# Two-layer trunk: latent and differential attention, gated mixing, gated feed-forward

A Trainium2 kernel in raw Bass, and a series of changes to it. Each change is traced through the code, then its result is given.

The kernel runs DEPTH = 2 layers over 272 tokens, each with eight MLA heads, four differential heads, sigmoid-gated mixing and a gated feed-forward, with a norm before and after the mixing part and the feed-forward. `sp` streams packed weights into the ring `w_raw`; `act` and `dve` split each slot into `w_hi` and `w_lo`, and `pe` forms each weight product as hi·hi, hi·lo and lo·hi into PSUM banks 0 to 3. Norm sums go through `act` (`root`), `dve` (`recip`) and `pe` (`spread`), which broadcasts the reciprocal across partitions in PSUM. `pool` adds squares, rotary parts and mixed outputs. Every engine has its own program, and counting semaphores such as `pe_done`, `tile_free`, `sig_ready` and `rope_in` order one engine against another or an engine against its own earlier writes.

## The inputs

The reference program's inputs, by name, type and shape:

~~~text
x: float32 [1, 256, 1024]
meta_tokens: float32 [16, 1024]
norm_mix_pre: float32 [2, 1024]
norm_mix_post: float32 [2, 1024]
norm_ffn_pre: float32 [2, 1024]
norm_ffn_post: float32 [2, 1024]
w_in: float32 [2, 1024, 4256]
mla_q_norm: float32 [2, 384]
mla_kv_norm: float32 [2, 256]
mla_w_uq: float32 [2, 384, 768]
mla_w_ukv: float32 [2, 256, 1024]
w_o_mla: float32 [2, 512, 1024]
diff_lambda: float32 [2, 4, 64]
diff_subln: float32 [2, 128]
w_o_diff: float32 [2, 512, 1024]
w_out: float32 [2, 1024, 1024]
w_gate_up: float32 [2, 1024, 5632]
w_down: float32 [2, 2816, 1024]
~~~

## The kernel

This version passes the check below. Parts that the changes do not touch are left out, as marked.

~~~python
import concourse.bass as bass
from concourse import mybir
from contextlib import ExitStack
import math
import numpy as np
P = 128
D_MODEL, SEQ, DEPTH, N_META = 1024, 256, 2, 16
TOK = SEQ + N_META
MLA_HEADS, NOPE, ROPE, MLA_V = 8, 64, 32, 64
Q_RANK, KV_RANK = 384, 256
DIFF_HEADS, DIFF_DH = 4, 64
DIFF_ROPE = DIFF_DH // 4
D_FF = -(-(8 * D_MODEL) // (3 * 256)) * 256
THETA, EPS = 500000.0, 1e-6
MLA_SCALE = 1.0 / math.sqrt(NOPE + ROPE)
DIFF_SCALE = 1.0 / math.sqrt(DIFF_DH)
LAM_INIT = [0.8 - 0.6 * math.exp(-0.3 * l) for l in range(DEPTH)]
MASKED = -1e30
KC = D_MODEL // P
QC, KVC = Q_RANK // P, KV_RANK // P
FC = D_FF // P
HW = NOPE + ROPE
DOWN_SPLIT = (6, 6, 5, 5)
SLOT = 8 * P
RING, RAW, AHEAD, BANKS = 8, 4, 6, 4
HI_AHEAD = AHEAD + 1
CH = [(0, 16), (16, 144), (144, 272)]
KEYS = [(0, 128), (128, 256), (256, 272)]
B0, B1, A0, A1 = 0, 272, 272, 416
HEAD_SUMS = 448
UNITS = DIFF_HEADS + MLA_HEADS
MAPS = 2 * DIFF_HEADS + MLA_HEADS
def first_map(u):
    return 2 * u if u < DIFF_HEADS else u + DIFF_HEADS
def token_chunks(t0):
    return [c for c in CH if c[0] >= t0]
NORMS = 7
PRE_MIX, NQ, NKV, NDIFF, POST_MIX, PRE_FFN, POST_FFN = range(NORMS)
PE_ADDS = {PRE_MIX, POST_MIX, PRE_FFN, POST_FFN}
LAST_NORM = NORMS * DEPTH - 1
CHUNKS = {PRE_MIX: KC, NQ: QC, NKV: KVC, POST_MIX: KC, PRE_FFN: KC, POST_FFN: KC}
ENDS = {"lat": [1] * 6, "dq": [1] * 4, "dk": [1] * 4, "dv": [1] * 4, "uq": [2, 2, 2], "ukv": [4, 4],
        "gate": [1] * 16, "oa": [2] * 4, "ob": [2] * 4, "out": [1] * 8, "gu": [1] * (2 * FC),
        "down": [0, 0, 0, 1] * KC}
TURNS = [("uq", 0), ("dv", 0), ("uq", 1), ("dv", 1), ("uq", 2), ("dv", 2), ("ukv", 0), ("dv", 3), ("ukv", 1)]
O_DQ = Q_RANK + KV_RANK + ROPE
O_DK = O_DQ + DIFF_HEADS * 2 * DIFF_DH
O_DV = O_DK + DIFF_HEADS * 2 * DIFF_DH
O_G = O_DV + DIFF_HEADS * 2 * DIFF_DH
G_MIXPRE, G_MIXPOST, G_FFNPRE, G_FFNPOST, G_Q, G_KV, G_SUB = 0, 8, 16, 24, 32, 35, 37
GAINS = 38
C_ID, C_MASK, C_MASKM, C_COSD, C_SIND, C_COSM, C_SINM = 0, 128, 256, 512, 784, 1056, 1328
C_ALL = 1600
class Plan:
    def __init__(self):
# ... lines 56 to 75 left out
        for l in range(DEPTH):
            for k in range(NORMS):
                if k in CHUNKS:
                    K = l * NORMS + k
# ... lines 80 to 87 left out
def build_trunk(nc: bass.Bass, xT, weights, gains, lam_in, consts, outT):
    f32, f32r, bf16 = mybir.dt.float32, mybir.dt.float32r, mybir.dt.bfloat16
    ALU, ACT, AX = mybir.AluOpType, mybir.ActivationFunctionType, mybir.AxisListType
    plan = Plan()
    ctx = ExitStack()
    with ctx:
        base = -(-nc.sbuf_base // 32) * 32
        def place(at, tensors):
            made = []
            for name, shape, dt in tensors:
                size = int(np.prod(shape[1:])) * (2 if dt == bf16 else 4)
                made.append(nc.alloc_sbuf_tensor_at(name, shape, dt, offset=at))
                at += -(-size // 32) * 32
            return made, at
# ... lines 102 to 159 left out
        ps = [ctx.enter_context(nc.psum_tensor(f"bank{i}", [P, 512], f32)) for i in range(8)]
        def sem(name):
            return ctx.enter_context(nc.semaphore(name))
# ... lines 163 to 173 left out
        r_ready, h_hi, h_lo = sem("r_ready"), sem("h_hi_ready"), sem("h_lo_ready")
        lat_ready_hi, lat_ready_lo = sem("lat_hi_ready"), sem("lat_lo_ready")
        rope_in, rope_done, kr_ready, k_copied, q_placed = (sem(n) for n in ("rope_in", "rope_done", "kr_ready", "k_copied", "q_placed"))
        v_ready, v_copied = sem("v_ready"), sem("v_copied")
        meta_half, meta_scores, meta_shift, meta_exp, meta_probs, meta_pt, meta_copied = (sem(n) for n in ("meta_half", "meta_scores", "meta_shift", "meta_exp", "meta_probs", "meta_pt", "meta_copied"))
        scores_ready, negmax_ready, exp_ready, probs_ready = (sem(n) for n in ("scores_ready", "negmax_ready", "exp_ready", "probs_ready"))
        pt_ready, pt_copied, pv_ready, out_hi, out_copied = (sem(n) for n in ("pt_ready", "pt_copied", "pv_ready", "out_hi", "out_copied"))
        od_squared, od_ready, od_hi_ready, od_lo_ready = sem("od_squared"), sem("od_ready"), sem("od_hi_ready"), sem("od_lo_ready")
        sig_ready, mix_ready, mix_hi, mix_lo = sem("sig_ready"), sem("mix_ready"), sem("mix_hi"), sem("mix_lo")
        silu_done, ff_prod, ff_hi_ready, ff_lo_ready = sem("silu_done"), sem("ff_prod"), sem("ff_hi_ready"), sem("ff_lo_ready")
        block = ctx.enter_context(nc.Block())
        def T0(l):
            return 0 if l < DEPTH - 1 else N_META
        def boundary_from(b):
            return N_META if b >= 2 * DEPTH - 1 else 0
        @block.sync
        def _(sp):
            def load(n, width, i=None, per=0):
                m = n if i is None else n + per * i
                if n >= RAW:
                    sp.wait_ge(lo_ready, m - RAW + 1)
                src = weights[bass.ds(m * P, P), 0:width] if i is not None else weights[m * P:(m + 1) * P, 0:width]
                sp.dma_start(w_raw[:, n % RAW, 0:width], src).then_inc(raw_in[n % RAW], 16)
            xc = xT.rearrange("p (k t) -> p k t", k=KC)
            sp.dma_start(gain[:, :, :], gains.rearrange("p (l g) -> p l g", l=DEPTH)).then_inc(gain_in, 16)
            two = weights[0:2 * P, :].rearrange("(s p) c -> p s c", s=2)
            for q in range(4):
                sp.dma_start(r[:, 2 * q:2 * q + 2, :], xc[:, 2 * q:2 * q + 2, :]).then_inc(x_in[q], 16)
                if q in (0, 2):
                    at = q * SLOT // 4
                    sp.dma_start(w_raw[:, 0:2, at:at + SLOT // 2], two[:, :, at:at + SLOT // 2]).then_inc(half_in[q // 2], 16)
            sp.dma_start(cst[:, 0:P], consts[:, 0:P]).then_inc(id_in, 16)
            load(2, SLOT)
            load(3, SLOT)
            load(4, SLOT)
            sp.dma_start(cst[:, P:], consts[:, 512:C_ALL]).then_inc(tables_in, 16)
            load(5, SLOT)
            sp.dma_start(stage, consts[:, P:512 + P].rearrange("p (a b) -> p a b", a=2)[:, :, 0:256]).then_inc(mask_in, 16)
            sp.dma_start(lam_raw, lam_in).then_inc(mask_in, 16)
            first = 6
            for l in range(DEPTH):
                d0 = plan.slot[l, "down", 0]
                whole = (d0 - first) // RING
                with sp.Fori(0, whole) as i:
                    for j in range(RING):
                        load(first + j, SLOT, i, RING)
                for n in range(first + whole * RING, d0):
                    load(n, SLOT)
                with sp.Fori(0, KC // 2) as i:
                    for j in range(RING):
                        load(d0 + j, DOWN_SPLIT[j % 4] * P, i, RING)
                first = d0 + 4 * KC
            out = outT.rearrange("p (k t) -> p k t", k=KC)
            for c in range(0, KC, 2):
                sp.wait_ge(r_ready, KC * (2 * DEPTH - 1) + c // 2 + 1)
                sp.dma_start(out[:, c:c + 2, :], r[:, c:c + 2, N_META:TOK]).then_inc(out_done, 16)
            sp.wait_ge(out_done, 16 * KC // 2)
        @block.scalar
        def _(act):
            def split(n, i=None, per=0):
                if n >= plan.slots:
                    return
                u, v = (0, 0) if i is None else (per * i, 4 * per * i)
                act.wait_ge(raw_in[n % RAW], 16 * (n // RAW + (n % RAW >= 2)) + v)
                if n >= RING:
                    act.wait_ge(pe_done, plan.slot_done[n - RING] + u)
                act.activation(w_hi[:, n % RING, :], w_raw[:, n % RAW, :], ACT.Copy).then_inc(hi_ready, 1)
            def square(K, c, src, t0):
                if c == 0:
# ... lines 243 to 245 left out
                else:
                    if plan.sq_free[K, c]:
                        how, value = plan.sq_free[K, c]
                        act.wait_ge(sq_added if how == "add" else norm_sum, value)
                    dst = sq[:, plan.sq_place[K, c], t0:]
                act.activation(dst, src, ACT.Square).then_inc(sq_ready, 1)
            def root(K, bank, width, t0, heads=1, col=0):
                act.wait_ge(norm_sum, K + 1)
                if K >= 2:
                    act.wait_ge(norm_rec, K - 1)
                n = heads * len(token_chunks(t0))
                act.activation(std[K % 2][:, 0:n], ps[bank][:, col:col + n], ACT.Sqrt, bias=eps, scale=1.0 / width).then_inc(norm_std, 1)
            def boundary(b, K, g, l):
                t0 = boundary_from(b)
                for c in range(KC):
                    act.wait_ge(r_ready, KC * (b - 1) + c + 1)
                    act.activation(hh[:, c, t0:], r[:, c, t0:], ACT.Copy, scale=gain[:, l, g + c:g + c + 1]).then_inc(h_hi, 1)
                    square(K, c, r[:, c, t0:], t0)
# ... lines 264 to 266 left out
            def first_hi(*chunks):
                for c in chunks:
                    act.wait_ge(x_in[c // 2], 16)
                    act.activation(hh[:, c, :], r[:, c, :], ACT.Copy, scale=gain[:, 0, G_MIXPRE + c:G_MIXPRE + c + 1]).then_inc(h_hi, 1)
            def quarter_split(q):
                act.wait_ge(half_in[q // 2], 16)
                cols = slice(q * SLOT // 4, (q + 1) * SLOT // 4)
                act.activation(w_hi[:, 0:2, cols], w_raw[:, 0:2, cols], ACT.Copy).then_inc(hi_ready if q == 3 else quarter_hi, 2 if q == 3 else 1)
            def first_squares(*chunks):
                for c in chunks:
                    square(0, c, r[:, c, :], 0)
# ... lines 278 to 291 left out
            for l in range(DEPTH):
                t0, K0 = T0(l), NORMS * l
                S = lambda name, i=0: plan.slot[l, name, i]
                TL = lambda name, i=0: plan.tile[l, name, i]
# ... lines 296 to 350 left out
                def hi_out(u):
                    if u < DIFF_HEADS:
                        return
                    h = u - DIFF_HEADS
                    o = 64 * (h % 2)
                    act.wait_ge(pv_ready, UNITS * l + u + 1)
                    act.activation(am_hi[o:o + 64, h // 2, t0:], ps[7][o:o + 64, t0:TOK], ACT.Copy).then_inc(out_hi, 1)
                def pt_evac(u):
                    act.wait_ge(pt_ready, UNITS * l + u + 1)
                    b = u % 2
                    act.activation(pt_edge[:, b, :], ps[6][0:16, 384:416], ACT.Copy)
                    act.activation(pt[:, b, :], ps[6][:, 0:384], ACT.Copy).then_inc(pt_copied, 1)
                for i in range(16):
                    u = i - 4
# ... lines 365 to 371 left out
                            act.activation(pm[:, 1, 128:256], pm[:, 0, 128:256], ACT.Exp, scale=DIFF_SCALE).then_inc(meta_exp, 1)
                        continue
                    exps(u)
                    if u >= 1:
                        hi_out(u - 1)
                    split(S("gate") + i + HI_AHEAD)
                    if u == 0 and l == 0:
                        act.wait_ge(meta_pt, 1)
                        act.activation(ptm[:, :, :], ps[7][0:16, 256:256 + 16 * UNITS].rearrange("p (a b) -> p a b", a=UNITS), ACT.Copy).then_inc(meta_copied, 1)
                    pt_evac(u)
                    if u == 5:
                        act.wait_ge(out_copied, UNITS * l + 4)
                        act.activation(b_t[:, :, t0:], od[:, :, t0:], ACT.Square).then_inc(od_squared, 1)
                hi_out(UNITS - 1)
                K = K0 + NDIFF
                root(K, 6, 2 * DIFF_DH, t0, DIFF_HEADS, HEAD_SUMS)
                for half in range(2):
                    act.wait_ge(tile_free, TL("gate") + 8 * half + 8)
                    act.activation(gates[:, 8 * half:8 * half + 8, t0:], gates[:, 8 * half:8 * half + 8, t0:], ACT.Sigmoid).then_inc(sig_ready, 1)
                    split(S("oa") + half + HI_AHEAD)
                for i in range(2, 4):
                    split(S("oa") + i + HI_AHEAD)
                    for d in range(2 * i - 4, 2 * i - 2):
                        act.wait_ge(od_ready, DIFF_HEADS * l + d + 1)
                        act.activation(od_hi[:, d, t0:], od[:, d, t0:], ACT.Copy, scale=gsub[:, l:l + 1]).then_inc(od_hi_ready, 1)
                def square_tile(K, t, m):
                    if m == KC - 2:
                        act.activation(idle_act, eps, ACT.Sqrt)
                    if m < KC - 1 and K != LAST_NORM:
                        act.wait_ge(tile_free, t + 1)
                        square(K, m, y[:, m, t0:], t0)
                    else:
                        act.wait_ge(pe_done, plan.tile_done[t])
                        square(K, m, ps[t % BANKS][:, t0:TOK], t0)
                def mix_split(m):
                    act.wait_ge(mix_ready, KC * l + m + 1)
                    act.activation(hh[:, m, t0:], gates[:, 8 + m, t0:], ACT.Copy).then_inc(mix_hi, 1)
                for i in range(4):
                    split(S("ob") + i + HI_AHEAD)
# ... lines 411 to 418 left out
                def pair(j, i=None, first=False):
# ... lines 420 to 423 left out
                    J = FC * l + j
                    split(s + HI_AHEAD, i, per)
                    if not first:
                        hi_ff(j - 1, i)
                    act.wait_ge(tile_free, t + 1 + o)
                    if J >= 2:
                        act.wait_ge(ff_prod, J - 1 + p)
                    act.activation(sbuf_[:, j % 2, t0:], gbuf[:, j % 2, t0:], ACT.Silu).then_inc(silu_done, 1)
                    split(s + 1 + HI_AHEAD, i, per)
                def hi_ff(j, i=None):
                    p = 0 if i is None else 4 * i
                    act.wait_ge(ff_prod, FC * l + j + 1 + p)
                    dst = ff_hi[:, j, t0:] if i is None else ff_hi[:, bass.ds(4 * i + j, 1), t0:]
                    src = pbuf[:, j % 2, t0:] if i is None else pbuf[:, j % 2:j % 2 + 1, t0:]
                    act.activation(dst, src, ACT.Copy).then_inc(ff_hi_ready, 1)
                pair(0, first=True)
                pair(1)
# ... lines 441 to 443 left out
                hi_ff(21)
                TD, SD = TL("down"), S("down")
                for m in range(KC):
                    for j in range(4):
                        split(SD + 4 * m + j + HI_AHEAD)
                    square_tile(K0 + POST_FFN, TD + m, m)
                root(K0 + POST_FFN, 7, D_MODEL, t0)
                if l < DEPTH - 1:
                    boundary(2 * l + 2, K0 + NORMS + PRE_MIX, G_MIXPRE, l + 1)
        @block.gpsimd
        def _(pool):
            def sum_squares(K, t0):
                for c in range(1, CHUNKS[K % NORMS] - (K % NORMS in PE_ADDS)):
                    pool.wait_ge(sq_ready, plan.sq0[K] + c + 1)
                    if c > 1:
                        pool.wait_ge(sq_added, plan.add0[K] + c - 1)
                    pool.tensor_tensor(acc[:, K % 2, t0:], acc[:, K % 2, t0:], sq[:, plan.sq_place[K, c], t0:], ALU.add).then_inc(sq_added, 1)
            def rope_add(l, i, dst, src):
                if i == 0:
                    pool.wait_ge(sq_added, plan.add0[NORMS * l + NKV] + KVC - 1)
                else:
                    pool.wait_ge(rope_done, 4 * l + i)
                pool.wait_ge(rope_in, 4 * l + i + 1)
                pool.tensor_tensor(dst, dst, src, ALU.add).then_inc(rope_done, 1)
            sum_squares(0, 0)
            for l in range(DEPTH):
                t0, K0 = T0(l), NORMS * l
                sum_squares(K0 + NQ, t0)
                sum_squares(K0 + NKV, 0)
                rope_add(l, 0, krope[64:96, :], b_t[64:96, 0, :])
                rope_add(l, 1, dqk[:, 0:4, t0:], rot["dq"][:, :, t0:])
                rope_add(l, 2, dqk[:, 4:8, :], rot["dk"])
                rope_add(l, 3, q_rot[:, :, t0:], rot["uq"][:, :, t0:])
                pool.wait_ge(rope_done, 4 * (l + 1))
                for m in range(KC):
                    pool.wait_ge(tile_free, plan.tile[l, "ob", m] + 1)
                    pool.tensor_tensor(gates[:, 8 + m, t0:], gates[:, 8 + m, t0:], gates[:, m, t0:], ALU.add).then_inc(mix_ready, 1)
                sum_squares(K0 + POST_MIX, t0)
                sum_squares(K0 + PRE_FFN, t0)
                def product(j, i=None):
                    o = 0 if i is None else RING * i
                    p = 0 if i is None else 4 * i
                    J = FC * l + j
                    pool.wait_ge(silu_done, J + 1 + p)
                    pool.wait_ge(tile_free, plan.tile[l, "gu", 0] + 2 * j + 2 + o)
                    if J >= 2:
                        pool.wait_ge(ff_lo_ready, J - 1 + p)
                    pool.tensor_tensor(pbuf[:, j % 2, t0:], sbuf_[:, j % 2, t0:], ubuf[:, j % 2, t0:], ALU.mult).then_inc(ff_prod, 1)
                product(0)
                product(1)
                with pool.Fori(0, 5) as i:
                    for j in range(2, 6):
                        product(j, i)
                sum_squares(K0 + POST_FFN, t0)
                if l < DEPTH - 1:
                    sum_squares(K0 + NORMS + PRE_MIX, 0)
        @block.vector
        def _(dve):
            steps = [0]
            def step(ins):
                steps[0] += 1
                ins.then_inc(dve_step, 1)
                return steps[0]
            def after(v):
                dve.wait_ge(dve_step, v)
            def split(n, i=None, per=0):
                if n >= plan.slots:
                    return
                u = 0 if i is None else per * i
                dve.wait_ge(hi_ready, n + 1 + u)
                dve.tensor_tensor(w_lo[:, n % RING, :], w_raw[:, n % RAW, :], w_hi[:, n % RING, :].bitcast(f32),
                                  ALU.subtract).then_inc(lo_ready, 1)
            def recip(K, t0, heads=1):
                n = heads * len(token_chunks(t0))
                dve.wait_ge(norm_std, K + 1)
                if K >= 2:
                    dve.wait_ge(norm_bc, K - 1)
                dve.reciprocal(rec[K % 2][:, 0:n], std[K % 2][:, 0:n]).then_inc(norm_rec, 1)
            def take(K, bank, dst, t0):
                dve.wait_ge(norm_bc, K + 1)
                dve.tensor_copy(dst[:, t0:], ps[bank][:, 64 + t0:64 + TOK]).then_inc(norm_ready, 1)
            def evac(t, dst, factor, rows=slice(0, P), t0=0):
                dve.wait_ge(pe_done, plan.tile_done[t])
                dve.tensor_tensor(dst, ps[t % BANKS][rows, t0:TOK], factor, ALU.mult).then_inc(tile_free, 1)
            def lo_part(b, c, g, l, t0):
                dve.wait_ge(h_hi, KC * b + c + 1)
                dve.scalar_tensor_tensor(out=hl[:, c, t0:], in0=r[:, c, t0:], scalar=gain[:, l, g + c:g + c + 1],
                                         in1=hh[:, c, t0:].bitcast(f32), op0=ALU.mult, op1=ALU.subtract).then_inc(h_lo, 1)
            def residual(b, K, gp, lp, t0):
                for c in range(KC):
                    if c:
                        dve.wait_ge(r_ready, KC * (b - 1) + c)
                    ins = dve.scalar_tensor_tensor(out=tres[:, t0:], in0=y[:, c, t0:], scalar=gain[:, lp, gp + c:gp + c + 1],
                                                   in1=ps[7][:, 64 + t0:64 + TOK], op0=ALU.mult, op1=ALU.mult)
                    if c < KC - 1:
                        after(step(ins))
                    else:
                        ins.then_inc(norm_ready, 1)
                        dve.wait_ge(norm_ready, K + 1)
                    dve.tensor_tensor(r[:, c, t0:], r[:, c, t0:], tres[:, t0:], ALU.add).then_inc(r_ready, 1)
                    if c:
                        lo_part(b, c - 1, *nxt(b), t0)
                lo_part(b, KC - 1, *nxt(b), t0)
            def nxt(b):
                return (G_FFNPRE, b // 2) if b % 2 else (G_MIXPRE, b // 2)
# ... lines 549 to 552 left out
            def quarter_split(q):
                dve.wait_ge(hi_ready if q == 3 else quarter_hi, 2 if q == 3 else q + 1)
                cols = slice(q * SLOT // 4, (q + 1) * SLOT // 4)
                dve.tensor_tensor(w_lo[:, 0:2, cols], w_raw[:, 0:2, cols], w_hi[:, 0:2, cols].bitcast(f32),
                                  ALU.subtract).then_inc(lo_ready if q == 3 else quarter_lo, 2 if q == 3 else 1)
# ... lines 558 to 579 left out
            def lambdas():
                dve.wait_ge(lam_exp, 1)
                for l in range(DEPTH):
                    v = step(dve.tensor_tensor(neglam[:, l:l + 1], lam_e[:, 2 * l + 1:2 * l + 2], lam_e[:, 2 * l:2 * l + 1], ALU.subtract))
                    after(v)
                    step(dve.tensor_scalar(neglam[:, l:l + 1], neglam[:, l:l + 1], LAM_INIT[l], None, ALU.subtract))
                    step(dve.tensor_scalar(gsub[:, l:l + 1], gain[:, l, G_SUB:G_SUB + 1], 1.0 - LAM_INIT[l], None, ALU.mult))
                after(steps[0])
                dve.memset(idle, 0.0).then_inc(const_ready, 1)
            for l in range(DEPTH):
                t0, K0 = T0(l), NORMS * l
                S = lambda name, i=0: plan.slot[l, name, i]
                TL = lambda name, i=0: plan.tile[l, name, i]
# ... lines 593 to 597 left out
                def rotary_factors():
                    for dst, tab in ((rc_d, cos_d), (rs_d, sin_d)):
                        step(dve.tensor_tensor(dst[:, :], rstd_h[:, :], tab, ALU.mult))
                    for dst, tab in ((rc_q, cos_m), (rs_q, sin_m)):
                        v = step(dve.tensor_tensor(dst[64:96, :], rstd_h[64:96, :], tab[64:96, :], ALU.mult))
                    after(v)
                for i in range(5):
                    c0 = t0 if i < QC else 0
                    if i >= 2 or l:
                        K = K0 + NQ if i < QC else K0 + NKV
# ... lines 608 to 613 left out
                    dve.scalar_tensor_tensor(out=lat_lo[:, i, c0:], in0=lat[:, i % 2, c0:], scalar=gain[:, l, G_Q + i:G_Q + i + 1],
                                             in1=lat_hi[:, i, c0:].bitcast(f32), op0=ALU.mult, op1=ALU.subtract).then_inc(lat_ready_lo, 1)
                    if i == 3 and l == 0:
                        lambda_sums()
# ... lines 618 to 623 left out
                swap_d = [(i + 8) % 16 if i < 16 else i for i in range(32)]
                dve.wait_ge(pe_done, plan.tile_done[t])
                v = step(dve.tensor_tensor(b_t[64:96, 0, :], ps[t % BANKS][64:96, 0:TOK], rs_q[64:96, :], ALU.mult))
                evac(t, krope[64:96, :], rc_q[64:96, :], rows=slice(64, 96))
                after(v)
                dve.wait_ge(tile_free, t + 1)
                dve.stream_shuffle(b_t[64:96, 0, :], b_t[64:96, 0, :], swap_m).then_inc(rope_in, 1)
                if l == 0:
                    lambdas()
                for st, base_c in (("dq", 0), ("dk", 4)):
                    c0 = t0 if st == "dq" else 0
                    b = rot[st]
                    if st == "dq":
                        dve.wait_ge(rope_done, 4 * l + 1)
                    for i in range(4):
                        split(S(st) + i + AHEAD)
                        t = TL(st) + i
                        dve.wait_ge(pe_done, plan.tile_done[t])
                        v = step(dve.tensor_tensor(b[:, i, c0:], ps[t % BANKS][:, c0:TOK], rs_d[:, c0:], ALU.mult))
                        evac(t, dqk[:, base_c + i, c0:], rc_d[:, c0:], t0=c0)
                        if st == "dq" and i == 3:
                            recip(K0 + NQ, t0)
                            recip(K0 + NKV, 0)
                        if st == "dk" and i == 1:
                            take(K0 + NQ, 7, rstd_q, t0)
                            take(K0 + NKV, 6, rstd_kv, 0)
                            dve.wait_ge(norm_ready, K0 + NKV + 1)
                            v = step(dve.tensor_tensor(rc_q[:, t0:], rstd_q[:, t0:], cos_m[:, t0:], ALU.mult))
                            v = step(dve.tensor_tensor(rs_q[:, t0:], rstd_q[:, t0:], sin_m[:, t0:], ALU.mult))
                    after(v)
                    dve.wait_ge(tile_free, TL(st) + 4)
                    dve.stream_shuffle(b[:, :, c0:], b[:, :, c0:], swap_d).then_inc(rope_in, 1)
                dve.wait_ge(kr_ready, l + 1)
                for st, i in TURNS:
                    if st != "ukv":
                        split(S(st, i) + AHEAD)
                    if st == "dv":
                        evac(TL("dv", i), dv_t[:, i, :], rstd_h[:, :])
                        if i == 0:
                            after(products)
                            dve.wait_ge(tile_free, TL("uq", 1) + 1)
                            dve.stream_shuffle(rot["uq"][:, :, t0:], rot["uq"][:, :, t0:], swap_m).then_inc(rope_in, 1)
                    elif st == "ukv":
                        for h in range(4 * i, 4 * i + 4):
                            evac(TL("ukv", h), kv_t[:, h, :], rstd_kv[:, :])
                            if h == 4 * i:
                                split(S(st, i) + AHEAD)
                    else:
                        for j in (2 * i, 2 * i + 1):
                            t = TL("uq", j)
                            dve.wait_ge(pe_done, plan.tile_done[t])
                            if j < 2:
                                products = step(dve.tensor_tensor(rot["uq"][:, j, t0:], ps[t % BANKS][:, t0:TOK], rs_q[:, t0:], ALU.mult))
                                evac(t, q_rot[:, j, t0:], rc_q[:, t0:], t0=t0)
                            else:
                                h = 2 * j - 4
                                dve.tensor_tensor(q_t[0:NOPE, h, t0:], ps[t % BANKS][0:NOPE, t0:TOK], rstd_q[0:NOPE, t0:], ALU.mult)
                                evac(t, q_t[0:NOPE, h + 1, t0:], rstd_q[NOPE:, t0:], rows=slice(NOPE, P), t0=t0)
                def gate(i):
                    evac(TL("gate") + i, gates[:, i, t0:], rstd_h[:, t0:], t0=t0)
                def unit_maps(u):
                    return [(4, 0, 0), (5, 1, 2)] if u < DIFF_HEADS else [(4 + u % 2, u % 2, 0)]
                def negmax(u):
                    U = UNITS * l + u
# ... lines 688 to 690 left out
                    for m, (bank, e, s) in enumerate(unit_maps(u)):
# ... lines 692 to 694 left out
                        after(v)
                        dve.tensor_scalar(mx[u % 2][:, s:s + 2], mx[u % 2][:, s:s + 2], -scale, None, ALU.mult).then_inc(negmax_ready, 1)
                def probs(u):
                    M = MAPS * l + first_map(u)
# ... lines 699 to 718 left out
                def out_part(u):
                    if u < DIFF_HEADS:
                        dve.wait_ge(pv_ready, UNITS * l + u + 1)
                        dve.tensor_copy(od[:, u, t0:], ps[7][:, t0:TOK]).then_inc(out_copied, 1)
                    else:
                        h = u - DIFF_HEADS
                        o = 64 * (h % 2)
                        dve.wait_ge(out_hi, MLA_HEADS * l + h + 1)
                        dve.tensor_tensor(am_lo[o:o + 64, h // 2, t0:], ps[7][o:o + 64, t0:TOK], am_hi[o:o + 64, h // 2, t0:].bitcast(f32),
                                          ALU.subtract).then_inc(out_copied, 1)
                for i in range(16):
                    u = i - 4
                    if u < 0:
                        split(S("gate") + i + AHEAD)
                        if i == 3 and l == 0:
# ... lines 734 to 747 left out
                            after(v)
                            dve.tensor_tensor(pm[:, 2, 128:192], pm[:, 2, 128:192], pm[:, 2, 192:256], ALU.add).then_inc(meta_probs, 1)
                        if i == 3:
                            negmax(0)
# ... lines 752 to 754 left out
                        negmax(u)
                    probs(u)
                    if u >= 1:
                        out_part(u - 1)
                    split(S("gate") + i + AHEAD)
                    gate(i)
                out_part(UNITS - 1)
                K = K0 + NDIFF
                recip(K, t0, DIFF_HEADS)
                dve.wait_ge(sig_ready, 2 * l + 1)
                for m in range(KC):
                    evac(TL("oa") + m, gates[:, m, t0:], gates[:, m, t0:], t0=t0)
                    if m == 2:
                        dve.wait_ge(norm_bc, K + 1)
                        for d in range(DIFF_HEADS):
                            dve.tensor_tensor(od[:, d, t0:], ps[4 + d][:, 64 + t0:64 + TOK], od[:, d, t0:], ALU.mult).then_inc(od_ready, 1)
                    if m in (4, 5):
                        for d in (2 * m - 8, 2 * m - 7):
                            dve.wait_ge(od_hi_ready, DIFF_HEADS * l + d + 1)
                            dve.scalar_tensor_tensor(out=od_lo[:, d, t0:], in0=od[:, d, t0:], scalar=gsub[:, l:l + 1],
                                                     in1=od_hi[:, d, t0:].bitcast(f32), op0=ALU.mult, op1=ALU.subtract).then_inc(od_lo_ready, 1)
                    if m % 2:
                        split(S("oa") + m // 2 + AHEAD)
                dve.memset(idle, 0.0).then_inc(norm_ready, 1)
                def mix_low(m):
                    dve.wait_ge(mix_hi, KC * l + m + 1)
                    dve.tensor_tensor(hl[:, m, t0:], gates[:, 8 + m, t0:], hh[:, m, t0:].bitcast(f32), ALU.subtract).then_inc(mix_lo, 1)
                dve.wait_ge(sig_ready, 2 * l + 2)
                for m in range(KC):
                    if m % 2 == 0:
                        split(S("ob") + m // 2 + AHEAD)
                    evac(TL("ob") + m, gates[:, 8 + m, t0:], gates[:, 8 + m, t0:], t0=t0)
                    if m >= 2:
                        mix_low(m - 2)
                mix_low(KC - 2)
                mix_low(KC - 1)
                def to_y(K, t, m):
                    if m < KC - 1 and K != LAST_NORM:
                        dve.wait_ge(pe_done, plan.tile_done[t])
                    else:
                        dve.wait_ge(sq_ready, plan.sq0[K] + m + 1)
                    if K == LAST_NORM:
                        dve.tensor_scalar(y[:, m, t0:], ps[t % BANKS][:, t0:TOK], gain[:, l, G_FFNPOST + m:G_FFNPOST + m + 1], None,
                                          ALU.mult).then_inc(tile_free, 1)
                    else:
                        dve.tensor_copy(y[:, m, t0:], ps[t % BANKS][:, t0:TOK]).then_inc(tile_free, 1)
                for m in range(KC):
                    split(S("out") + m + AHEAD)
                    to_y(K0 + POST_MIX, TL("out") + m, m)
                recip(K0 + POST_MIX, t0)
                dve.wait_ge(norm_bc, K0 + POST_MIX + 1)
                residual(2 * l + 1, K0 + POST_MIX, G_MIXPOST, l, t0)
                split(S("gu") + AHEAD)
# ... lines 808 to 810 left out
                def pair(j, i=None, first=False):
# ... lines 812 to 814 left out
                    J = FC * l + j
                    if not first:
                        split(s + AHEAD, i, RING)
                    for k, buf in ((0, gbuf), (1, ubuf)):
                        dve.wait_ge(pe_done, plan.tile_done[t + k] + o)
                        if J >= 2:
                            dve.wait_ge(ff_prod if k else silu_done, J - 1 + p)
                        dve.tensor_tensor(buf[:, j % 2, t0:], ps[(t + k) % BANKS][:, t0:TOK], rstd_h[:, t0:], ALU.mult).then_inc(tile_free, 1)
                        if k == 0:
                            split(s + 1 + AHEAD, i, RING)
                    if not first:
                        lo_ff(j - 1, i)
                def lo_ff(j, i=None):
                    p = 0 if i is None else 4 * i
                    dve.wait_ge(ff_hi_ready, FC * l + j + 1 + p)
                    at_j = slice(j, j + 1) if i is None else bass.ds(4 * i + j, 1)
                    dve.tensor_tensor(ff_lo[:, at_j, t0:], pbuf[:, j % 2:j % 2 + 1, t0:], ff_hi[:, at_j, t0:].bitcast(f32),
                                      ALU.subtract).then_inc(ff_lo_ready, 1)
# ... lines 833 to 838 left out
                for m in range(KC):
                    for j in range(4):
                        split(S("down") + 4 * m + j + AHEAD)
                    to_y(K0 + POST_FFN, TL("down") + m, m)
                recip(K0 + POST_FFN, t0)
                dve.wait_ge(norm_bc, K0 + POST_FFN + 1)
                if l < DEPTH - 1:
                    residual(2 * l + 2, K0 + POST_FFN, G_FFNPOST, l, t0)
            rstd2 = ps[7][:, None, 64 + N_META:64 + TOK].to_broadcast([P, 2, SEQ])
            for c in range(0, KC, 2):
                after(step(dve.tensor_tensor(y[:, c:c + 2, N_META:], y[:, c:c + 2, N_META:], rstd2, ALU.mult)))
                dve.tensor_tensor(r[:, c:c + 2, N_META:], r[:, c:c + 2, N_META:], y[:, c:c + 2, N_META:], ALU.add).then_inc(r_ready, 1)
        @block.tensor
        def _(pe):
            def slot_ready(n, i=None):
                pe.wait_ge(lo_ready, n + 1 + (0 if i is None else RING * i))
            def bank_free(t, i=None, per=0):
                if t >= BANKS:
                    pe.wait_ge(tile_free, t - BANKS + 1 + (0 if i is None else per * i))
            def block(t, n, at, width, hi, lo, t0, first, last):
                dst = ps[t % BANKS][0:width, t0:TOK]
                wh, wl = (w[:, n % RING, at:at + width] for w in (w_hi, w_lo))
                pe.matmul(dst, wh, hi, start=first, stop=False)
                pe.matmul(dst, wh, lo, start=False, stop=False)
                return pe.matmul(dst, wl, hi, start=False, stop=last)
            def tile(t, n, at, width, src, t0, i=None, per=0, inside=None):
                bank_free(t, i, per)
                for k, (a, b) in enumerate(src):
                    if inside and k in inside:
                        inside[k]()
                    mm = block(t, n, at + k * width, width, a, b, t0, k == 0, k == len(src) - 1)
                mm.then_inc(pe_done, 1)
            def first_tiles(tiles, ready, before=None, spread_factors=None):
                if tiles[0][1]:
# ... lines 873 to 875 left out
                for k in range(KC):
# ... lines 877 to 886 left out
                    for t, n, src, t0 in tiles:
                        mm = pe.matmul(ps[t % BANKS][:, t0:TOK], w_hi[:, n % RING, k * P:(k + 1) * P], src[k][1],
                                       start=False, stop=k == KC - 1)
                        if k == KC - 1:
                            mm.then_inc(pe_done, 1)
            def sums(a, bank, col, srcs, count=True, last_ready=None):
                chunks = token_chunks(a)
                for s, src in enumerate(srcs):
# ... lines 895 to 899 left out
                if count:
                    mm.then_inc(norm_sum, 1)
            def norm_sums(K, bank, t0):
                k = K % NORMS
                pe.wait_ge(sq_added, plan.add0[K] + CHUNKS[k] - 1 - (k in PE_ADDS))
                before = K - 1 if k == NKV else K
                if before > 0:
                    pe.wait_ge(norm_ready, before)
                parts = [acc[:, K % 2, :]] + ([sq[:, plan.sq_place[K, CHUNKS[k] - 1], :]] if k in PE_ADDS else [])
                sums(t0, bank, 0, parts, last_ready=lambda: pe.wait_ge(sq_ready, plan.sq0[K] + CHUNKS[k]))
            def spread(K, bank, t0, col=0, count=True):
                for c, (a, b) in enumerate(token_chunks(t0)):
                    n = b - a
                    mm = pe.matmul(ps[bank][:, 64 + a:64 + b], rec[K % 2][0:n, col + c:col + c + 1].to_broadcast([n, P]),
                                   ident[0:n, 0:n], start=True, stop=True)
                if count:
                    mm.then_inc(norm_bc, 1)
            def keep_clock(n):
                for _ in range(n):
                    pe.matmul(ps[6][:, 0:P], identb[:, :], identb[:, :], start=True, stop=True)
            def post_norm(K):
                norm_sums(K, 7, t0)
                keep_clock(10)
                norm_spread(K, 7, t0)
                keep_clock(28)
            def norm_spread(K, bank, t0):
                pe.wait_ge(norm_rec, K + 1)
                spread(K, bank, t0)
            pe.wait_ge(warm_ready, 1)
            keep_clock(50)
            for l in range(DEPTH):
                t0, K0 = T0(l), NORMS * l
                S = lambda name, i=0: plan.slot[l, name, i]
                TL = lambda name, i=0: plan.tile[l, name, i]
# ... lines 934 to 952 left out
                def latent_spreads():
                    norm_spread(K0 + NQ, 7, t0)
                    norm_spread(K0 + NKV, 6, 0)
# ... lines 956 to 990 left out
                def qk(u, a, b):
                    if u < DIFF_HEADS:
                        return [(dqk[o:o + 64, u, a:b], dqk[o:o + 64, 4 + u, :]) for o in (0, 64)]
                    h = u - DIFF_HEADS
                    return [(q_t[0:96, h, a:b], k_t[0:96, h, :])]
                def keys_ready():
                    pe.wait_ge(rope_done, 4 * (l + 1))
                    pe.wait_ge(q_placed, 4 * (l + 1))
                    pe.wait_ge(kr_ready, l + 1)
                    pe.wait_ge(k_copied, MLA_HEADS * (l + 1))
# ... lines 1001 to 1010 left out
                def meta_transposes():
                    pe.wait_ge(meta_probs, 1)
                    for u in range(UNITS):
                        m = 8 + u if u < DIFF_HEADS else u - DIFF_HEADS
                        mm = pe.matmul(ps[7][0:16, 256 + 16 * u:272 + 16 * u], pm[:, 2, 16 * m:16 * m + 16], ident[0:16, 0:16],
                                       start=True, stop=True)
                    mm.then_inc(meta_pt, 1)
                def scores(u):
                    U = UNITS * l + u
# ... lines 1020 to 1028 left out
                def head_sums(d):
                    pe.wait_ge(od_squared, l + 1)
                    sums(t0, 6, HEAD_SUMS + len(token_chunks(t0)) * d, [b_t[:, d, :]], d == DIFF_HEADS - 1)
                def first_scores():
                    pe.wait_ge(v_copied, 9 * (l + 1))
                    scores(0)
# ... lines 1035 to 1042 left out
                def pv(u):
                    U = UNITS * l + u
# ... lines 1045 to 1083 left out
                K = K0 + NDIFF
# ... lines 1085 to 1094 left out
                def heads_ready(k):
                    if k == 1:
                        pv(UNITS - 1)
                    pe.wait_ge(out_copied, UNITS * l + DIFF_HEADS + 2 * (k + 1))
# ... lines 1099 to 1164 left out
def pack_weights(w_in, w_uq, w_ukv, w_oa, w_ob, w_out, w_gu, w_down):
    plan = Plan()
    packed = np.zeros((plan.slots, P, SLOT), np.float32)
    def blocks(w, k0, k1, c0, width):
        a = w[k0 * P:k1 * P, c0:c0 + width]
        return a.reshape(k1 - k0, P, width).transpose(1, 0, 2).reshape(P, (k1 - k0) * width)
    def put(n, parts):
        at = 0
        for a in parts:
            packed[n, :, at:at + a.shape[1]] = a
            at += a.shape[1]
    for l in range(DEPTH):
        S = lambda name, i=0: plan.slot[l, name, i]
# ... lines 1178 to 1206 left out
def kernel(x, meta_tokens, norm_mix_pre, norm_mix_post, norm_ffn_pre, norm_ffn_post, w_in, mla_q_norm,
# ... lines 1208 to 1210 left out
    A = lambda a: np.asarray(a)
# ... lines 1212 to 1222 left out
    ins = [nc.dram_tensor(k, v.shape, f32, kind="ExternalInput").ap() for k, v in arrays.items()]
    out = nc.dram_tensor("out_t", (P, KC * SEQ), f32, kind="ExternalOutput").ap()
# ... lines 1225 to 1229 left out
~~~

## The check

Each version is built for the chip and then run in the instruction-level simulator with its race detector on. The run must end, and the outputs must be finite and agree with the reference within bounds. A version can fail by a data race (a PSUM bank conflict among them), a semaphore race, a deadlock, NaN or inf, wrong values, a read of memory that it has not written, or a refusal by the build. The simulator fills memory that was never written with NaN and refuses most reads of bytes that still belong to an earlier tile.

## Change 1, to the kernel above

~~~diff
--- before.py
+++ after.py
@@ -180,6 +180,7 @@
         pt_ready, pt_copied, pv_ready, out_hi, out_copied = (sem(n) for n in ("pt_ready", "pt_copied", "pv_ready", "out_hi", "out_copied"))
         od_squared, od_ready, od_hi_ready, od_lo_ready = sem("od_squared"), sem("od_ready"), sem("od_hi_ready"), sem("od_lo_ready")
         sig_ready, mix_ready, mix_hi, mix_lo = sem("sig_ready"), sem("mix_ready"), sem("mix_hi"), sem("mix_lo")
+        last_factor, last_scaled, last_pair = sem("last_factor"), sem("last_scaled"), sem("last_pair")
         silu_done, ff_prod, ff_hi_ready, ff_lo_ready = sem("silu_done"), sem("ff_prod"), sem("ff_hi_ready"), sem("ff_lo_ready")
         block = ctx.enter_context(nc.Block())
         def T0(l):
@@ -224,8 +225,11 @@
                         load(d0 + j, DOWN_SPLIT[j % 4] * P, i, RING)
                 first = d0 + 4 * KC
             out = outT.rearrange("p (k t) -> p k t", k=KC)
-            for c in range(0, KC, 2):
-                sp.wait_ge(r_ready, KC * (2 * DEPTH - 1) + c // 2 + 1)
+            for c in (0, 2, KC - 2, 4):
+                if c == KC - 2:
+                    sp.wait_ge(last_pair, 1)
+                else:
+                    sp.wait_ge(r_ready, KC * (2 * DEPTH - 1) + c // 2 + 1)
                 sp.dma_start(out[:, c:c + 2, :], r[:, c:c + 2, N_META:TOK]).then_inc(out_done, 16)
             sp.wait_ge(out_done, 16 * KC // 2)
         @block.scalar
@@ -450,6 +454,8 @@
                 root(K0 + POST_FFN, 7, D_MODEL, t0)
                 if l < DEPTH - 1:
                     boundary(2 * l + 2, K0 + NORMS + PRE_MIX, G_MIXPRE, l + 1)
+            act.wait_ge(norm_bc, LAST_NORM + 1)
+            act.activation(rstd_h[:, N_META:], ps[7][:, 64 + N_META:64 + TOK], ACT.Copy).then_inc(last_factor, 1)
         @block.gpsimd
         def _(pool):
             def sum_squares(K, t0):
@@ -497,6 +503,12 @@
                 sum_squares(K0 + POST_FFN, t0)
                 if l < DEPTH - 1:
                     sum_squares(K0 + NORMS + PRE_MIX, 0)
+            pool.wait_ge(last_factor, 1)
+            pool.wait_ge(tile_free, plan.tile[DEPTH - 1, "down", KC - 1] + 1)
+            c, late = KC - 2, slice(N_META, TOK)
+            pool.tensor_tensor(y[:, c:, late], y[:, c:, late], rstd_h[:, None, late].to_broadcast([P, 2, SEQ]), ALU.mult).then_inc(last_scaled, 1)
+            pool.wait_ge(last_scaled, 1)
+            pool.tensor_tensor(r[:, c:, late], r[:, c:, late], y[:, c:, late], ALU.add).then_inc(last_pair, 1)
         @block.vector
         def _(dve):
             steps = [0]
@@ -845,7 +857,7 @@
                 if l < DEPTH - 1:
                     residual(2 * l + 2, K0 + POST_FFN, G_FFNPOST, l, t0)
             rstd2 = ps[7][:, None, 64 + N_META:64 + TOK].to_broadcast([P, 2, SEQ])
-            for c in range(0, KC, 2):
+            for c in range(0, KC - 2, 2):
                 after(step(dve.tensor_tensor(y[:, c:c + 2, N_META:], y[:, c:c + 2, N_META:], rstd2, ALU.mult)))
                 dve.tensor_tensor(r[:, c:c + 2, N_META:], r[:, c:c + 2, N_META:], y[:, c:c + 2, N_META:], ALU.add).then_inc(r_ready, 1)
         @block.tensor
~~~

The change moves the last pair of chunks of the final residual from `dve` to `pool`, which multiplies by a copy of the factor that `act` makes in `rstd_h`, and reorders the output DMAs. Two things are to be checked: whether `act` and `dve` may both read `ps[7]` after `norm_bc`, and whether `pool` touches `rstd_h`, `y` and `r` only after every earlier access it depends on.

`act` waits on `norm_bc` for `LAST_NORM + 1`, which is 14, and then reads `ps[7][:, 64 + N_META:64 + TOK]` on all 128 partitions. In layer 1 `dve` waits on `norm_bc` for `K0 + POST_FFN + 1`, which is 7 + 6 + 1 = 14, and reads the same 256 columns through `rstd2` for c = 0, 2 and 4. One `spread` releases both engines. After it, `dve` waits only on its own `dve_step`, and `act` waits on nothing from `dve`.

The Trainium skill's PSUM page counts a ScalarE read and a VectorE read of one bank in the same 32-partition quadrant as a collision, and says the hardware neither arbitrates nor stalls. The copy into `rstd_h` and the first `dve` multiply are therefore an unordered pair on bank 7, a fault on the chip as well.

`pool` waits for `last_factor`, raised by that same copy, and for the `tile_free` count that follows `to_y` of chunks 6 and 7. Its new accesses all stand behind the copy, so bank 7 is where the program breaks.

Verdict: it fails with a data race.

Result: the version failed with a data race.

~~~text
PsumBankConflict: PSUM bank conflict (core 0): Activation READ(bank7) and the earlier DVE READ(bank7) both use PSUM bank 7, partitions 0-31, and nothing orders them: the earlier instruction is DVE instruction #1000 and engine Activation is only synchronized with DVE instructions through #999. Two engines may not access one 2048-byte PSUM bank within the same 32-partition quadrant at the same time, reads included and whether or not their bytes overlap (here partitions 0-127 on DVE and 0-127 on Activation): the bank is one single-ported RAM per partition and the hardware does not arbitrate. On trn2 the NEFF runs to completion and NRT reports TRAINIUM_NC_ERROR_TYPE_PSUM_COLLISION (NRT_EXEC_COMPLETED_WITH_ERR, code 1004), a colliding read can return corrupted data and a colliding Activation or DVE write is mostly dropped; measured for every pairing of a PE write, an Activation read or write and a DVE read or write in one block, clean across quadrants and across banks. Order the two with a semaphore wait, or put them on different banks. (neuron-cc's scheduler fences such pairs, in a pass concourse does not run; Tile serializes the accesses to each PSUM bank.)
[cut]
~~~

## Change 2, to the kernel above

This one passes the check and is taken as given; some later changes start from it.

~~~diff
--- before.py
+++ after.py
@@ -382,13 +382,13 @@
                     if u == 5:
                         act.wait_ge(out_copied, UNITS * l + 4)
                         act.activation(b_t[:, :, t0:], od[:, :, t0:], ACT.Square).then_inc(od_squared, 1)
+                root(K0 + NDIFF, 6, 2 * DIFF_DH, t0, DIFF_HEADS, HEAD_SUMS)
                 hi_out(UNITS - 1)
-                K = K0 + NDIFF
-                root(K, 6, 2 * DIFF_DH, t0, DIFF_HEADS, HEAD_SUMS)
-                for half in range(2):
-                    act.wait_ge(tile_free, TL("gate") + 8 * half + 8)
-                    act.activation(gates[:, 8 * half:8 * half + 8, t0:], gates[:, 8 * half:8 * half + 8, t0:], ACT.Sigmoid).then_inc(sig_ready, 1)
-                    split(S("oa") + half + HI_AHEAD)
+                for q in range(4):
+                    act.wait_ge(tile_free, TL("gate") + 4 * q + 4)
+                    act.activation(gates[:, 4 * q:4 * q + 4, t0:], gates[:, 4 * q:4 * q + 4, t0:], ACT.Sigmoid).then_inc(sig_ready, 1)
+                    if q % 2:
+                        split(S("oa") + q // 2 + HI_AHEAD)
                 for i in range(2, 4):
                     split(S("oa") + i + HI_AHEAD)
                     for d in range(2 * i - 4, 2 * i - 2):
@@ -761,8 +761,9 @@
                 out_part(UNITS - 1)
                 K = K0 + NDIFF
                 recip(K, t0, DIFF_HEADS)
-                dve.wait_ge(sig_ready, 2 * l + 1)
                 for m in range(KC):
+                    if m % 4 == 0:
+                        dve.wait_ge(sig_ready, 4 * l + m // 4 + 1)
                     evac(TL("oa") + m, gates[:, m, t0:], gates[:, m, t0:], t0=t0)
                     if m == 2:
                         dve.wait_ge(norm_bc, K + 1)
@@ -910,8 +911,7 @@
             def spread(K, bank, t0, col=0, count=True):
                 for c, (a, b) in enumerate(token_chunks(t0)):
                     n = b - a
-                    mm = pe.matmul(ps[bank][:, 64 + a:64 + b], rec[K % 2][0:n, col + c:col + c + 1].to_broadcast([n, P]),
-                                   ident[0:n, 0:n], start=True, stop=True)
+                    mm = pe.transpose(ps[bank][:, 64 + a:64 + b], rec[K % 2][0:n, col + c:col + c + 1].to_broadcast([n, P]), ident[0:n, 0:n])
                 if count:
                     mm.then_inc(norm_bc, 1)
             def keep_clock(n):
~~~

## Change 3, on top of change 2

~~~diff
--- before.py
+++ after.py
@@ -378,6 +378,8 @@
                     if u == 0 and l == 0:
                         act.wait_ge(meta_pt, 1)
                         act.activation(ptm[:, :, :], ps[7][0:16, 256:256 + 16 * UNITS].rearrange("p (a b) -> p a b", a=UNITS), ACT.Copy).then_inc(meta_copied, 1)
+                    if u == UNITS - 1:
+                        act.activation(idle_act, eps, ACT.Sqrt)
                     pt_evac(u)
                     if u == 5:
                         act.wait_ge(out_copied, UNITS * l + 4)
@@ -780,8 +782,9 @@
                 def mix_low(m):
                     dve.wait_ge(mix_hi, KC * l + m + 1)
                     dve.tensor_tensor(hl[:, m, t0:], gates[:, 8 + m, t0:], hh[:, m, t0:].bitcast(f32), ALU.subtract).then_inc(mix_lo, 1)
-                dve.wait_ge(sig_ready, 2 * l + 2)
                 for m in range(KC):
+                    if m % 4 == 0:
+                        dve.wait_ge(sig_ready, 4 * l + m // 4 + 3)
                     if m % 2 == 0:
                         split(S("ob") + m // 2 + AHEAD)
                     evac(TL("ob") + m, gates[:, 8 + m, t0:], gates[:, 8 + m, t0:], t0=t0)
@@ -911,7 +914,8 @@
             def spread(K, bank, t0, col=0, count=True):
                 for c, (a, b) in enumerate(token_chunks(t0)):
                     n = b - a
-                    mm = pe.transpose(ps[bank][:, 64 + a:64 + b], rec[K % 2][0:n, col + c:col + c + 1].to_broadcast([n, P]), ident[0:n, 0:n])
+                    mm = pe.matmul(ps[bank][:, 64 + a:64 + b], rec[K % 2][0:n, col + c:col + c + 1].to_broadcast([n, P]),
+                                   ident[0:n, 0:n], start=True, stop=True)
                 if count:
                     mm.then_inc(norm_bc, 1)
             def keep_clock(n):
~~~

The change adds a dummy `ACT.Sqrt` into `idle_act` before the last unit's `pt_evac`, splits the "ob" wait on `sig_ready` into two, and returns `spread` to `pe.matmul`. Two things are to be checked: whether the values `4 * l + m // 4 + 3` match the sigmoid quarters covering `gates` chunks 8 to 15, and whether the write of `idle_act` is ordered against its other accesses.

Per layer, sigmoid quarter q covers `gates[:, 4 * q:4 * q + 4, t0:]` and raises `sig_ready` to 4l + q + 1. Chunks 8 to 11 are q = 2 and chunks 12 to 15 are q = 3. The "ob" `evac` of tile m reads chunk 8 + m: m = 0 waits for 4l + 3 and m = 4 for 4l + 4, so 3 and 4 in layer 0, 7 and 8 in layer 1. Layer 0 ends at 4, so no layer 1 wait passes on old counts.

These waits cannot block. In the "oa" loop, the `split` at m = 5 already waited for `hi_ready` of slot `S("oa")` + 8, which `act` splits behind the q = 3 sigmoid.

The new `act.activation(idle_act, eps, ACT.Sqrt)` runs at u = 11 with no wait and no increment. `square_tile` holds the same write at m = 6, on the same engine. Between any two writes of `idle_act`, `act` passes waits in `split` for `pe_done`, raised behind `lo_ready` and so behind `hi_ready` of splits that it issued after the first of the two, so the write is ordered, and it moves no count. `spread` again multiplies by `ident` with `start=True, stop=True` into the same columns, with the same `norm_bc` increment.

Verdict: it passes the check.

Result: the version passed the check.

## Change 4, to the kernel above

~~~diff
--- before.py
+++ after.py
@@ -910,8 +910,7 @@
             def spread(K, bank, t0, col=0, count=True):
                 for c, (a, b) in enumerate(token_chunks(t0)):
                     n = b - a
-                    mm = pe.matmul(ps[bank][:, 64 + a:64 + b], rec[K % 2][0:n, col + c:col + c + 1].to_broadcast([n, P]),
-                                   ident[0:n, 0:n], start=True, stop=True)
+                    mm = pe.transpose(ps[bank][:, 64 + a:64 + b], rec[K % 2][0:n, col + c:col + c + 1].to_broadcast([n, P]), ident[0:n, 0:n])
                 if count:
                     mm.then_inc(norm_bc, 1)
             def keep_clock(n):
~~~

The change replaces the matmul against `ident` in `spread` by `pe.transpose` of the same broadcast `rec` column. Two things are to be checked: whether the transpose accepts these operands and puts the same fp32 values at the same columns of `ps[bank]`, and whether its effect on the bank's written-bits leaves every other accumulation in that bank correct.

`pe.matmul(out, lhsT, rhs)` gives lhsT.T @ rhs, and a TensorE transpose is a matmul in transpose mode that gives in.T @ identity. Here `rec[K % 2][0:n, ...]` broadcast to [n, 128] is the first operand and `ident[0:n, 0:n]` the second in both forms. The result is [128, n] with n = b - a, 16 or 128, which is the size of `ps[bank][:, 64 + a:64 + b]`. Every column holds the same `rec` value as before, and `norm_bc` still rises once per `spread` that has `count` set.

The replaced matmul had `start=True`, so it already cleared the written-bits of its whole bank in all four quadrants and set those of its columns. The Trainium skill's PSUM page says that such clearing leaves data untouched, that an fp32 transpose sets the bits of its outputs, and that several transposes packed into one bank are safe because nothing accumulates.

`norm_spread` also waits for `norm_rec`, which follows `norm_std` and hence `norm_sum`, so the sums at column 0 are finished and read. The two or three chunks lie in disjoint columns, and, with the clearing flag that the page gives such packed transposes, the bits left behind are the same as before.

Verdict: it passes the check.

Result: the version passed the check.

## Change 5, on top of change 3

~~~diff
--- before.py
+++ after.py
@@ -632,6 +632,10 @@
                 dve.stream_shuffle(b_t[64:96, 0, :], b_t[64:96, 0, :], swap_m).then_inc(rope_in, 1)
                 if l == 0:
                     lambdas()
+                def swap_diff(st, products, c0):
+                    after(products)
+                    dve.wait_ge(tile_free, TL(st) + 4)
+                    dve.stream_shuffle(rot[st][:, :, c0:], rot[st][:, :, c0:], swap_d).then_inc(rope_in, 1)
                 for st, base_c in (("dq", 0), ("dk", 4)):
                     c0 = t0 if st == "dq" else 0
                     b = rot[st]
@@ -652,9 +656,8 @@
                             dve.wait_ge(norm_ready, K0 + NKV + 1)
                             v = step(dve.tensor_tensor(rc_q[:, t0:], rstd_q[:, t0:], cos_m[:, t0:], ALU.mult))
                             v = step(dve.tensor_tensor(rs_q[:, t0:], rstd_q[:, t0:], sin_m[:, t0:], ALU.mult))
-                    after(v)
-                    dve.wait_ge(tile_free, TL(st) + 4)
-                    dve.stream_shuffle(b[:, :, c0:], b[:, :, c0:], swap_d).then_inc(rope_in, 1)
+                    if st == "dq":
+                        swap_diff(st, v, c0)
                 dve.wait_ge(kr_ready, l + 1)
                 for st, i in TURNS:
                     if st != "ukv":
@@ -677,6 +680,8 @@
                             if j < 2:
                                 products = step(dve.tensor_tensor(rot["uq"][:, j, t0:], ps[t % BANKS][:, t0:TOK], rs_q[:, t0:], ALU.mult))
                                 evac(t, q_rot[:, j, t0:], rc_q[:, t0:], t0=t0)
+                                if j:
+                                    swap_diff("dk", v, 0)
                             else:
                                 h = 2 * j - 4
                                 dve.tensor_tensor(q_t[0:NOPE, h, t0:], ps[t % BANKS][0:NOPE, t0:TOK], rstd_q[0:NOPE, t0:], ALU.mult)
@@ -914,8 +919,7 @@
             def spread(K, bank, t0, col=0, count=True):
                 for c, (a, b) in enumerate(token_chunks(t0)):
                     n = b - a
-                    mm = pe.matmul(ps[bank][:, 64 + a:64 + b], rec[K % 2][0:n, col + c:col + c + 1].to_broadcast([n, P]),
-                                   ident[0:n, 0:n], start=True, stop=True)
+                    mm = pe.transpose(ps[bank][:, 64 + a:64 + b], rec[K % 2][0:n, col + c:col + c + 1].to_broadcast([n, P]), ident[0:n, 0:n])
                 if count:
                     mm.then_inc(norm_bc, 1)
             def keep_clock(n):
~~~

The change moves the "dk" shuffle, with its waits, into a helper `swap_diff` called after the second "uq" tile, and makes `spread` use `pe.transpose`. Two things are to be checked: whether `rope_in` still advances in the order that `rope_add` expects, and whether the writes of `rc_q` and `rs_q` are complete before the first "uq" products read them.

`rope_add` expects the `rope_in` steps in the order `krope`, "dq", "dk", "uq". `dve` still shuffles `krope` first and then "dq" inside the loop. The "dk" shuffle now comes at j = 1 of turn ("uq", 0), and the "uq" shuffle in turn ("dv", 0). That is four increments per layer in the awaited order, so this place holds.

`rc_q` and `rs_q` are written in the "dk" pass at i = 1, just after `dve` waits for `norm_ready`, a count that covers the two `take` copies but not these two writes. The old `after(v)` at the end of the "dk" pass covered them. Now only "dq" calls `swap_diff` there, and the "dk" call, with its `after(products)`, follows both products at j = 0 and j = 1. In layer 0 the j = 0 product therefore reads `rs_q` with no wait that reaches its write, and the following `evac` reads `rc_q` the same way.

The Trainium skill's VectorE page reports that one intervening DVE op removed such stale reads. Several ops stand between, so by that measurement the chip is unharmed, but the race detector demands a semaphore.

Verdict: it fails with a data race.

Result: the version failed with a data race.

~~~text
RaceCondition: Single-core race (core 0)
READ(rsin_q_63) without proper synchronization with prior op WRITE(rsin_q_63) which is DVE instruction #82, but this READ is only synchronized with DVE instructions through #80.
Prior Instruction I-2468 : DVE TensorTensor out=[dt.float32@rsin_q_63_set:[[272, 128], [1, 272]]] in=[dt.float32@rstd_q_57_set:[[272, 128], [1, 272]], dt.float32@cst_64_set+944:[[1216, 128], [1, 272]]] op=AluOpType.mult  update:S[dve_step]++1
Current Instruction I-2485 : DVE TensorTensor wait:S[pe_done]>=15 out=[dt.float32@gates_74_set+1632:[[4352, 128], [1, 272]]] in=[dt.float32@bank2_set:[[512, 128], [1, 272]], dt.float32@rsin_q_63_set:[[272, 128], [1, 272]]] op=AluOpType.mult  update:S[dve_step]++1
~~~

## Change 6, on top of change 2

~~~diff
--- before.py
+++ after.py
@@ -761,9 +761,8 @@
                 out_part(UNITS - 1)
                 K = K0 + NDIFF
                 recip(K, t0, DIFF_HEADS)
+                dve.wait_ge(sig_ready, 2 * l + 1)
                 for m in range(KC):
-                    if m % 4 == 0:
-                        dve.wait_ge(sig_ready, 4 * l + m // 4 + 1)
                     evac(TL("oa") + m, gates[:, m, t0:], gates[:, m, t0:], t0=t0)
                     if m == 2:
                         dve.wait_ge(norm_bc, K + 1)
@@ -911,7 +910,8 @@
             def spread(K, bank, t0, col=0, count=True):
                 for c, (a, b) in enumerate(token_chunks(t0)):
                     n = b - a
-                    mm = pe.transpose(ps[bank][:, 64 + a:64 + b], rec[K % 2][0:n, col + c:col + c + 1].to_broadcast([n, P]), ident[0:n, 0:n])
+                    mm = pe.matmul(ps[bank][:, 64 + a:64 + b], rec[K % 2][0:n, col + c:col + c + 1].to_broadcast([n, P]),
+                                   ident[0:n, 0:n], start=True, stop=True)
                 if count:
                     mm.then_inc(norm_bc, 1)
             def keep_clock(n):
~~~

The change replaces the two "oa" waits on `sig_ready` by one for `2 * l + 1`, with four increments per layer kept, and returns `spread` to `pe.matmul`. Two things are to be checked: whether in both layers each "oa" `evac` reads its `gates` chunk after that chunk's sigmoid, and whether the "ob" `evac` calls, under the wait `2 * l + 2`, do the same.

Quarter q of the sigmoids covers `gates` chunks 4q to 4q + 3 and raises `sig_ready` to 4l + q + 1. In layer 0 the wait for 1 orders chunks 0 to 3. At m = 3 the `split` waits for `hi_ready` of slot `S("oa")` + 7, which `act` splits behind the q = 1 sigmoid, so chunks 4 to 7 are ordered too.

In layer 1 the wait asks for 2 · 1 + 1 = 3. Layer 0 posted four increments, so the wait is already met, while the first sigmoid of layer 1 posts the fifth. Before it, `out_part(UNITS - 1)` awaited `out_hi`, raised by `hi_out(UNITS - 1)`, which `act` issues just ahead of that sigmoid; `recip` awaited the still earlier `root`. Nothing orders the `evac` of m = 0, which reads `gates[:, 0, t0:]`, behind the in-place sigmoid of chunks 0 to 3, and that is the race.

The "ob" waits ask for 2 and 4, short of 4l + 4. Those reads hold all the same: at m = 4 and 5 `dve` awaits `od_hi_ready`, raised behind all four sigmoids in ScalarE's strict FIFO queue. The fault lies in "oa" alone.

Verdict: it fails with a data race.

Result: the version failed with a data race.

~~~text
RaceCondition: Single-core race (core 0)
READ(gates_74) without proper synchronization with prior op WRITE(gates_74) which is Activation instruction #516, but this READ is only synchronized with Activation instructions through #515.
Prior Instruction I-1582 : ACT Activation wait:S[tile_free]>=160 out=[dt.float32@gates_74_set+16:[[4352, 128], [272, 4], [1, 256]]] in=[dt.float32@gates_74_set+16:[[4352, 128], [272, 4], [1, 256]], 0, 1, 0] func=ActivationFunctionType.Sigmoid  update:S[sig_ready]++1
Current Instruction I-3754 : DVE TensorTensor wait:S[pe_done]>=197 out=[dt.float32@gates_74_set+16:[[4352, 128], [1, 256]]] in=[dt.float32@bank0_set+16:[[512, 128], [1, 256]], dt.float32@gates_74_set+16:[[4352, 128], [1, 256]]] op=AluOpType.mult  update:S[tile_free]++1
  F
~~~

## Change 7, on top of change 3

~~~diff
--- before.py
+++ after.py
@@ -632,6 +632,10 @@
                 dve.stream_shuffle(b_t[64:96, 0, :], b_t[64:96, 0, :], swap_m).then_inc(rope_in, 1)
                 if l == 0:
                     lambdas()
+                def swap_diff(st, products, c0):
+                    after(products)
+                    dve.wait_ge(tile_free, TL(st) + 4)
+                    dve.stream_shuffle(rot[st][:, :, c0:], rot[st][:, :, c0:], swap_d).then_inc(rope_in, 1)
                 for st, base_c in (("dq", 0), ("dk", 4)):
                     c0 = t0 if st == "dq" else 0
                     b = rot[st]
@@ -677,6 +681,8 @@
                             if j < 2:
                                 products = step(dve.tensor_tensor(rot["uq"][:, j, t0:], ps[t % BANKS][:, t0:TOK], rs_q[:, t0:], ALU.mult))
                                 evac(t, q_rot[:, j, t0:], rc_q[:, t0:], t0=t0)
+                                if j:
+                                    swap_diff("dk", v, 0)
                             else:
                                 h = 2 * j - 4
                                 dve.tensor_tensor(q_t[0:NOPE, h, t0:], ps[t % BANKS][0:NOPE, t0:TOK], rstd_q[0:NOPE, t0:], ALU.mult)
@@ -914,8 +920,7 @@
             def spread(K, bank, t0, col=0, count=True):
                 for c, (a, b) in enumerate(token_chunks(t0)):
                     n = b - a
-                    mm = pe.matmul(ps[bank][:, 64 + a:64 + b], rec[K % 2][0:n, col + c:col + c + 1].to_broadcast([n, P]),
-                                   ident[0:n, 0:n], start=True, stop=True)
+                    mm = pe.transpose(ps[bank][:, 64 + a:64 + b], rec[K % 2][0:n, col + c:col + c + 1].to_broadcast([n, P]), ident[0:n, 0:n])
                 if count:
                     mm.then_inc(norm_bc, 1)
             def keep_clock(n):
~~~

The change adds a helper `swap_diff`, calls it for "dk" after the second "uq" tile with the in-loop shuffle kept, and makes `spread` use `pe.transpose`. Two things are to be checked: whether `rot["dk"]` holds the swapped products, with no write under way, when `rope_add` reads it, and whether the `rope_in` increments per layer match the values `4 * l + i + 1` that `rope_add` awaits.

The kept in-loop line shuffles `rot["dk"]` in place and raises `rope_in` as its only increment. At j = 1 of turn ("uq", 0), `swap_diff("dk", v, 0)` shuffles the same four chunks again. Its `after(products)` receives `v`, the step of the i = 3 "dk" product, and its `tile_free` wait asks for `TL(st) + 4`. Both were met before the first shuffle was issued, and neither names that shuffle.

The second shuffle therefore reads `rot["dk"]` with no semaphore ordering it behind the first shuffle's write, a race on that buffer already in layer 0. The data is wrong besides: `swap_d` sends i to (i + 8) % 16 below 16, so two passes restore the unswapped products. `rope_add` for "dk", released by the first shuffle, may also overlap the second.

`rope_in` now rises five times per layer: `krope`, "dq", "dk", "dk", "uq". `rope_add` with i = 3 awaits 4l + 4, which in layer 0 the second "dk" shuffle supplies ahead of the "uq" shuffle. That fault needs the second shuffle to finish, so the race at its own read is met first.

Verdict: it fails with a data race.

Result: the version failed with a data race.

~~~text
RaceCondition: Single-core race (core 0)
READ(gates_74) without proper synchronization with prior op WRITE(gates_74) which is DVE instruction #89, but this READ is only synchronized with DVE instructions through #88.
Prior Instruction I-2483 : DVE StreamShuffle wait:S[tile_free]>=14 out=[dt.float32@gates_74_set+2176:[[4352, 128], [1, 1088]]] in=[dt.float32@gates_74_set+2176:[[4352, 128], [1, 1088]]] mask=(8, 9, 10, 11, 12, 13, 14, 15, 0, 1, 2, 3, 4, 5, 6, 7, 16, 17, 18, 19, 20, 21, 22, 23, 24, 25, 26, 27, 28, 29, 30, 31)  update:S[rope_in]++1
[cut]
~~~
